# A change to a kernel

A Trainium2 kernel in raw Bass. Each change is traced through the code before it is run; then its result is given, and at the end why.

## The inputs

From the reference program:

~~~python
D_MODEL = 1024
BATCH = 1
SEQ = 512
DEPTH = 1
GRID_W = 64
ATT_HEADS = 8
ATT_KV_HEADS = 2
ATT_HEAD_DIM = 64
ATT_WIDTH = ATT_HEADS * ATT_HEAD_DIM
ATT_KV_WIDTH = ATT_KV_HEADS * ATT_HEAD_DIM
ROPE_AXIS_DIM = ATT_HEAD_DIM // 2
ROPE_THETA = 10000.0
Q_BLOCK = 128
HG_HEADS = 4
HG_F_DIM = 128
HG_I_DIM = 128
HG_F_WIDTH = HG_HEADS * HG_F_DIM
HG_WIDTH = HG_HEADS * HG_I_DIM
HG_CHUNK = 64
MIN_FORGET = 1e-6
N_BRANCHES = 2
N_EXPERTS = 16
EC_CAPACITY_FACTOR = 2
EXPERT_FF = 2048
NORM_EPS = 1e-6
IN_SPLITS = (ATT_WIDTH, ATT_KV_WIDTH, ATT_KV_WIDTH,
             HG_F_WIDTH, HG_F_WIDTH, HG_F_WIDTH,
             HG_WIDTH, HG_WIDTH,
             N_BRANCHES * D_MODEL)
IN_WIDTH = sum(IN_SPLITS)
D_MIX = D_MODEL
C_CONV = D_MIX // 2
C_POOL = D_MIX - C_CONV
CONV_HEADS = 8
CONV_WIDTH = 31
POOL_WINDOWS = (2, 4, 8, 16)
N_POOL_GROUPS = len(POOL_WINDOWS)
POOL_GROUP = C_POOL // N_POOL_GROUPS
D_IN = 2 * C_CONV + C_POOL
RMS_EPS = 1e-6
LN_EPS = 1e-5
def setup_inputs(seed=0):
    out = dict(first_inputs(seed))
    for name, value in second_inputs(seed + 1).items():
        if name != "x":
            out[name + "_2"] = value
    return out
def setup_inputs(seed=0):
    import zlib
    import numpy as np
    out = dict(_drawn_inputs(seed))
    spreads = {}
    factors = {'ada_b': 4.084,
     'norm_mix_w': 8.0,
     'norm_ffn_w': 7.7,
     'q_norm_w': 8.0,
     'k_norm_w': 8.0,
     'hg_norm_w': 8.0,
     'b_in_2': 57.424,
     'b_dw_2': 115.526,
     'ln_b_2': 200.0,
     'g_mix_2': 8.0,
     'ln_g_2': 64.0,
     's_pool_2': 8.0,
     'g_ffn_2': 8.0}
    for name, (base, spread) in spreads.items():
        noise = np.random.default_rng([zlib.crc32(name.encode()), seed]).standard_normal(out[name].shape)
        drawn = base * np.exp(spread * noise) if base else spread * noise
        out[name] = __import__('jax').numpy.asarray(drawn.astype(out[name].dtype))
    for name, factor in factors.items():
        out[name] = (out[name] * factor).astype(out[name].dtype)
    return out
~~~

## The kernel

This version passes the check below. Parts that the changes do not touch are left out, as marked.

~~~python
from contextlib import ExitStack
import numpy as np
import concourse.bass as bass
from concourse import mybir
F32 = mybir.dt.float32
F32R = mybir.dt.float32r
U32 = mybir.dt.uint32
ALU = mybir.AluOpType
ACT = mybir.ActivationFunctionType
AX = mybir.AxisListType.X
S, D, TC = 512, 1024, 4
BASE = 16512
KD = D // 128
NE, CAP, FF = 16, 64, 2048
# ... lines 15 to 22 left out
for _n, _w in (("ident", 128), ("ones", 128), ("tri", 128), ("o512", 128), ("iota", 64), ("popc", 64),
# ... lines 24 to 26 left out
NCST = _o
VEC = {}
_o = 0
for _n, _w in (("nmw", 8), ("nfw", 8), ("qn", 1), ("kn", 1), ("lb", 8), ("hgw", 1), ("bin", 12), ("wdw", 124),
               ("bdw", 4), ("lng", 4), ("lnb", 4), ("spool", 4), ("gmix", 8), ("gffn", 8), ("c", 8),
               ("wr", 128), ("wpool", 512), ("eps6", 1), ("eps5", 1)):
    VEC[_n] = (_o, _w)
    _o += _w
NVEC = _o
NSMALL = 960
W, NR0 = 2048, 6
HEAD = -(-(NCST + NVEC + NSMALL) // 8) * 8 + 2048
WORK = HEAD + NR0 * W
AR = 52992
O_CST, O_VEC, O_SMALL = 0, NCST, NCST + NVEC
GATE1, GATE2 = HEAD - 2048, HEAD - 1024
HT = WORK
# ... lines 44 to 46 left out
PT = Q0 + 1024
# ... lines 48 to 59 left out
assert KC + 1024 <= AR
# ... lines 61 to 65 left out
XS2, H2T = PT, HT + 4096
# ... lines 67 to 69 left out
HIDT, XET = X + 4096, X + 5120
OH, OHW, OHWT = GATE1, GATE1 + 512, O_SMALL + NSMALL - 512
NEAR = CST["tri"][0]
DEAD = O_CST + CST["rot"][0]
SLOT = [HEAD + W * i for i in range(NR0)] + [HT + W * (i + 3) for i in range(3)] + [HT, HT + W] + [XET + 1024 + W * i for i in range(5)] + [DEAD]
SLOT += [HGT, PT + 3072]
SLOT += [YE, YE + W, YE + 2 * W, HT + 2 * W]
assert O_CST == 0 and SG == DEAD
assert YE + 3 * W == XET
SCR2 = X + 4096
assert XS2 + 4096 <= YE and SLOT[15] + W <= AR and SLOT[18] + W <= X and DEAD + W <= NCST
# ... lines 81 to 86 left out
assert DG + 4096 <= X
# ... lines 88 to 91 left out
HIDO = WORK
TQ = HIDO + FT * 512
XHO = TQ + 2048
assert XHO + 4096 <= X
WO = X + 4096
XLO = WO + 8192
assert XLO + 4096 <= AR
def ring_plan():
    keys = [("ada", k) for k in range(8)]
    for pr in range(2):
        keys += [("hq", pr), ("hf", pr, 0), ("hf", pr, 1), ("hv", pr), ("hg", pr)]
        if pr == 0:
            keys += [("at", n) for n in range(3)]
    slots = [2, 1, 3, 0, 4, 5, 1, 0] + [3 + i % 3 for i in range(len(keys) - 8)]
    more = [("bg", h, br) for h in range(2) for br in range(2)]
    for i, key in enumerate([("cb", 0), ("cb", 1), ("c0", 2), ("c1", 2), ("cb", 2), ("c0", 3), ("c1", 3), ("cb", 3)]):
        more += [key, ("ada", 8 + 2 * i), ("ada", 9 + 2 * i)]
    n = len(keys) - 8
    for key in more:
        slots.append(17 + key[1] % 2 if key[0] == "ada" else 3 + n % 3)
        n += key[0] != "ada"
    i = more.index(("c0", 3))
    keys += more[:i] + [("wo", 0)] + more[i:] + [("wo", i) for i in range(1, 4)]
    slots.insert(len(slots) - len(more) + i, 16)
    slots += [4, 5, 0]
    pairs = ((13, 14), (11, 12), (7, 8), (2, 3), (4, 5), (9, 10), (0, 1), (22, 6))
    ex = []
    for k in range(KD):
# ... lines 120 to 143 stand in the diff
    uses, plan = {}, {}
    before = {}
    for key, room in zip(keys, slots):
        both = room if isinstance(room, tuple) else (room,)
        s = both[0]
        uses[s] = uses.get(s, 0) + (2 if key[0] == "cb" else 1)
        plan[key] = (s, uses[s], [before[i] for i in both if i in before], both)
        for i in both:
            before[i] = key
    return plan
def weave(*gens, until=None):
    gens = [g if isinstance(g, tuple) else (g, 1) for g in gens]
    while gens:
        for g in list(gens):
            for _ in range(g[1]):
                try:
                    next(g[0])
                except StopIteration:
                    gens.remove(g)
                    if g[0] is until:
# ... lines 164 to 169 left out
    def __init__(self, e, sem):
        self.e, self.sem, self.n = e, sem, 0
    def __call__(self, ins):
        ins.then_inc(self.sem, 1)
        self.n += 1
        self.e.wait_ge(self.sem, self.n)
SEMS = (
    "l_vec l_cst l_x l_ab l_out "
    "own_act own_dve p_zero a_c d_small d_ada "
    "r_a r_d sc1 t_pe t_d t_a ac_pe "
    "hp_pe hp_sg hp_sn hp_v hp_q hp_f gt_pe gt_s gt_d "
    "lv_pe lv_dg lv_kc lv_st lv_cp lv_c128 lv_c256 lv_sq lv_ln lv_rs lv_o1 lv_og "
    "ap_pe ap_sq ap_n ap_ln ap_rs ap_w ap_r ap_s ap_c ap_q ap_k ap_v ap_va "
    "at_s at_m at_e at_p at_t at_c at_av at_o bg_pe bg_a "
    "mg_ga mg_gb mg_pa mg_pb mg_sa mg_sb mg_a mg_b mg_m ar_pe ar_a ad_d "
    "wo_pe wo_t wo_x rt_pe rt_e rt_d "
    "x_g x_oh x_xa x_xd x_ow x_ot x_oc x_gu x_sl x_hd x_ht x_hc x_dn x_ym x_cb x_ca "
    "fx_h fx_l fw_h fw_l pads dg i2_pe gl_sg gl_u cv_pe cv_d pw_in pw_o po_pe po_y ln_pe dv sqv ln_a y_d y_a "
    "o2_pe o2_x sx_h sx_l fs_h fs_l ff_pe ff_s ff_m hs_h hs_l dn_pe dn_e fin_x fin_a fin_o"
).split()
def build(nc, t, out):
    with ExitStack() as ctx:
        parts = []
        for name, start, end in (("stay", 0, HEAD), ("ring", HEAD, WORK), ("work", WORK, AR)):
            parts.append((start, end, nc.alloc_sbuf_tensor_at(name, [128, end - start], F32, offset=BASE + 4 * start)))
        PS = ctx.enter_context(nc.psum_tensor("ps", [128, 8, 512], F32))
        s = {n: ctx.enter_context(nc.semaphore(n)) for n in SEMS}
        ring = [ctx.enter_context(nc.semaphore(f"r{i}")) for i in range(len(SLOT))]
        plan = ring_plan()
        got = {key: (ring[slot], 16 * use) for key, (slot, use, _, _) in plan.items()}
        def area(rows, o, n):
            for start, end, tensor in parts:
                if start <= o < end:
                    assert o + n <= end
                    return tensor[rows, o - start:o - start + n]
        def at(o, n):
            return area(slice(0, 128), o, n)
        def rows(a, b, o, n):
            return area(slice(a, b), o, n)
        def raw(o, dims):
            b = at(o, 1)
            return bass.AP(b.tensor, b.offset, [b.ap[0]] + [list(d) for d in dims])
        def raw_ps(bk, o, dims):
            b = PS[:, bk, o:o + 1]
            return bass.AP(b.tensor, b.offset, [b.ap[0]] + [list(d) for d in dims])
        def bank(b, n=512, o=0):
            return PS[:, b, o:o + n]
        def cst(n):
            return at(O_CST + CST[n][0], CST[n][1])
        def vec(n):
            return at(O_VEC + VEC[n][0], VEC[n][1])
        def vcol(n, i):
            return at(O_VEC + VEC[n][0] + i, 1)
        small_top = [O_SMALL]
        def small(n):
            o = small_top[0]
            small_top[0] += n
            assert small_top[0] <= OHWT
            return o
        def piece(key, k=8):
            return at(SLOT[plan[key][0]], W).rearrange("p (k n) -> p k n", k=k)
        def flat(key):
            return at(SLOT[plan[key][0]], W)
# ... lines 233 to 244 stand in the diff
        WL = [part(f"wl{i}", WO + 6144 - 2048 * i, 2048) for i in range(2)]
        HH0 = part("hh0", SLOT[5], 2048)
        FH, FL = part("fh", SLOT[0], 4096), part("fl", HT, 4096)
        FWH = [part("fwh0", SLOT[2], 2048), part("fwh1", GATE1, 2048), part("fwh2", PB + 512, 1024), part("fwh3", SGH, 1024)]
        FWL = {i: part(f"fwl{i}", SLOT[i], 2048) for i in (3, 4, 5)}
        MGL = part("mgl", MG, 4096)
        WOH = [part("woh0", SLOT[8], 2048)[:, :], FWH[0][:, :], FH[:, 2048:4096], FWL[3][:, :]]
        WOL = [part("wol0", SLOT[16], 2048)[:, :], FWL[4][:, :], FWL[5][:, :], FH[:, 0:2048]]
        YH = part("yh", DG, 4096)
        YCL, YPL = part("ycl", YC, 2048), part("ypl", YP, 2048)
        O2H = [part("o2h0", SLOT[14], 2048)[:, :], part("o2h1", GATE1, 2048)[:, :], FWH[0][:, :], FWL[3][:, :]]
        O2L = [part("o2l0", SLOT[13], 2048)[:, :], part("o2l1", SLOT[15], 2048)[:, :], FH[:, 0:2048], FH[:, 2048:4096]]
        def y_raw(k):
            return at(YC + 512 * k if k < 4 else YP + 512 * (k - 4), 512)
        def y_low(k):
            return YCL[:, 512 * k:512 * k + 512] if k < 4 else YPL[:, 512 * (k - 4):512 * (k - 4) + 512]
        hidf = part("hidf", HIDO, FT * 512, F32)
        csg, cact = small(8), small(8)
        lbe, lbr, lbs, lbv, oml = small(8), small(8), small(8), small(8), small(8)
        st1, st2, st3, st4, fin = small(8), small(8), small(8), small(8), small(8)
# ... lines 265 to 274 left out
        r16 = lambda o: raw(o, [(1, 4), (0, 16)])
        diag = lambda hh: raw(PT + 2048 * hh, [(640, 4), (1, 128)])
# ... lines 277 to 292 left out
        w_in, w2c = t["w_in"], t["w_in_2"]
        def source(key):
            kind = key[0]
            if kind == "ada":
                j, k = key[1] // 8, key[1] % 8
                if j == 0:
                    c0, r0 = 1024 * (1 - k // 4), 256 * (k % 4)
                    return t["ada_w"][r0:r0 + 256, c0:c0 + 1024].rearrange("(b p) n -> p b n", p=128)
                return t["ada_w"][k * 128:(k + 1) * 128, j * 2048:(j + 1) * 2048]
            if kind in ("hq", "hv", "hg"):
                return col(w_in, {"hq": 3, "hv": 9, "hg": 11}[kind] + key[1])
            if kind == "hf":
                return col(w_in, 5 + 2 * key[2] + key[1])
            if kind == "at":
                return col(w_in, key[1])
            if kind == "bg":
                return col(w_in, 13 + 4 * key[2] + key[1])
            if kind in ("c0", "c1"):
                return col(w_in, (13 if kind == "c0" else 17) + key[1])
            if kind in ("wo", "o2"):
# ... lines 313 to 323 stand in the diff
            if kind == "ed2":
                r0 = 512 * key[2]
                return t["w_exp_down"][key[1], r0:r0 + 512, :].rearrange("(p q) n -> p (q n)", q=4)
            if kind == "i2":
                return col(w2c, key[1])
            f = key[1]
            if f < 22:
                return col(t["w_up_2" if f % 2 else "w_gate_2"], f // 2)
            n = f - 22
            return t["w_down_2"][n * 256:(n + 1) * 256, :].rearrange("(k p) n -> p k n", p=128)
        def rooms_of(key):
            kind = key[0]
            if kind == "ada" and key[1] < 8:
# ... lines 337 to 343 stand in the diff
            return piece(key, 4 if kind in ("wo", "o2") else 8)
        T2_BANKS = (2, 3, 4, 5, 6, 7, 0, 1)
        FS_O2, FS0 = 4, 8
        SXH_O2, SXL_O2, SX0 = 8, 8, 16
        Y_ORDER = (7, 6, 0, 1, 2, 3, 5, 4)
        I2 = {3: 3, 1: 4, 2: 7, 0: 8, 5: 10, 4: 12}
        def last_reader(key):
            kind = key[0]
            if kind == "ada":
                return s["d_ada"], key[1] + 1
            if kind in ("hq", "hf", "hv"):
                return s["hp_pe"], 8 * key[1] + {"hq": 2, "hv": 8}.get(kind, 4 + 2 * key[-1])
            if kind == "hg":
                return s["gt_pe"], 2 * key[1] + 2
            if kind == "at":
                return (s["ap_pe"], 2 * key[1] + 2) if key[1] < 2 else (s["ap_v"], 1)
            if kind == "bg":
                return s["bg_pe"], 4 * key[1] + 2 * key[2] + 2
            if kind == "c0":
                return s["mg_ga"], 2 * key[1] - 2
            if kind == "c1":
                return s["mg_gb"], 2 * key[1] - 2
            if kind == "cb":
# ... lines 367 to 374 stand in the diff
            if kind == "ed":
                return s["x_dn"], 8 * key[1] + key[2] + 1
            if kind == "i2":
                return s["i2_pe"], I2[key[1]]
            if kind == "o2":
                return s["o2_pe"], 4 * (key[1] // 2) + 4
            return s["fs_l"], FS0 + key[1] + 1
        halves = []
        for pr in range(2):
            for key in [("hq", pr), ("hf", pr, 0), ("hf", pr, 1), ("hv", pr), ("hg", pr)] + ([("at", n) for n in range(3)] if pr == 0 else []):
                halves += [(key, 0), (key, 1)]
        halves += [(("bg", x // 4, x // 2 % 2), x % 2) for x in range(8)]
        for half in (2, 3):
            halves += [(("c0", half), 0), (("c0", half), 1), (("c1", half), 0), (("c1", half), 1)]
        half_no = {h: n for n, h in enumerate(halves)}
        MERGE = half_no[("c0", 2), 0]
        BG = half_no[("bg", 0, 0), 0]
        def hi_room(n):
            return n % 4 if n < BG else n % 2 if n < MERGE else (4, 5, 0, 1)[(n - MERGE) % 4]
        def hi_before(n):
# ... lines 395 to 412 left out
        def half_views(n):
# ... lines 414 to 416 left out
            lo = FWL[plan[key][0]][:, :].rearrange("p (k n) -> p k n", k=8)[:, :, 128 * j:128 * j + 128]
# ... lines 418 to 433 left out
        def _(e):
            opened = set()
            for key, (slot, _, before, both) in plan.items():
# ... lines 437 to 447 left out
                if key[0] in ("eg", "eu", "ed") and slot not in opened:
                    assert both == (slot,)
# ... lines 450 to 468 left out
                if key[0] == "cb":
                    for i, n in enumerate(("w_branch_att", "w_branch_hg")):
                        src = t[n][:, 256 * key[1]:256 * key[1] + 256].rearrange("(k p) n -> p k n", p=128)
                        e.dma_start(piece(key)[:, 4 * i:4 * i + 4, :], src).then_inc(ring[slot], 16)
                elif key[:2] == ("ed", NE - 1):
                    r0, c0 = 512 * (key[2] % 4), 512 * (key[2] // 4)
                    src = t["w_exp_down"][NE - 1, r0:r0 + 512, c0:c0 + 512].rearrange("(k p) n -> p k n", p=128)
                    e.dma_start(piece(key, 4), src).then_inc(ring[slot], 16)
                else:
                    e.dma_start(rooms_of(key), source(key)).then_inc(ring[slot], 16)
        @block.tensor
        def _(e):
# ... lines 481 to 483 left out
                        each(k)
                    i = e.matmul(bank(bk), piece(key)[:, off + k, 128 * j:128 * j + 128], rhs(k), start=(k == 0), stop=(k == (last or nk) - 1))
                return i
            def split_ready(n):
                e.wait_ge(s["fw_l"], n + 1)
            def dense_w(bk, key, j, ks=range(8), each=None):
                n = half_no[key, j]
                _, hi, lo = half_views(n)
                if ks[0] == 0:
                    split_ready(n)
                for k in ks:
                    if each is not None:
                        each(k)
                    x = slice(512 * k, 512 * k + 512)
                    e.matmul(bank(bk), hi[:, k, :], FH[:, x], start=(k == 0), stop=False)
                    e.matmul(bank(bk), hi[:, k, :], FL[:, x], start=False, stop=False)
                    i = e.matmul(bank(bk), lo[:, k, :], FH[:, x], start=False, stop=(k == 7))
                return i
            def dense_tok(bk, key, tc, n, lhs, o=0, c0=0):
# ... lines 503 to 513 stand in the diff
                    bk = banks[k % 4]
                    for c in range(TC):
                        if k == 0:
                            e.wait_ge(*ready(c))
                        if c == 0:
                            free(k)
                        i = e.transpose(bank(bk, 128, 128 * c), at(xs + 1024 * c + 128 * k, 128), ident)
                    i.then_inc(done, 1)
                    if behind is not None:
                        behind(k)
            e.wait_ge(s["l_cst"], 16)
            e.wait_ge(s["d_small"], 1)
            e.wait_ge(*got["ada", 0])
            for i in range(8):
                for b in range(2):
                    e.matmul(bank(7, 1, 8 + i), piece(("ada", 0), 2)[:, b, 128 * i:128 * i + 128], at(cact + b, 1), start=(i + b == 0), stop=False)
            e.wait_ge(s["d_ada"], 4)
            for i in range(8):
                p = e.matmul(bank(7, 1, 8 + i), at(ACC + 1024 + 128 * i, 128), ones[:, 0:1], start=False, stop=(i == 7))
            p.then_inc(s["ac_pe"], 1)
            def turn_1(k, c):
                return e.transpose(bank(k, 128, 128 * c), at(XS + 1024 * c + 128 * k, 128), ident)
# ... lines 536 to 542 left out
            for i in range(8):
                p = e.matmul(bank(7 - i // 4, 1, i), at(ACC + 128 * i, 128), ones[:, 0:1], start=True, stop=True)
# ... lines 545 to 553 left out
            def hg_proj(pr):
                for g in range(8):
# ... lines 556 to 575 left out
                    else:
# ... lines 577 to 580 left out
                        lo = FWL[plan[key][0]]
# ... lines 582 to 613 left out
            def at_proj():
# ... lines 615 to 627 left out
                for tc in range(TC):
                    p = e.transpose(bank(1, 128, 128 * tc), at(TMP + 1024 + 128 * tc, 128), ident)
# ... lines 630 to 640 left out
            def hg_levels(pr):
# ... lines 642 to 653 left out
                for li, h in enumerate(LEVELS):
                    for hh in range(2):
# ... lines 656 to 658 left out
                        for c in range(TC):
                            o = 512 * hh + 128 * c
                            p = e.matmul(bank(bk, 128, 128 * c), at(KC + o, 128), raw(QQ + o, [(2 * h, 64 // h), (1024 + h, 2), (1, h)]),
# ... lines 662 to 714 left out
            def attention():
# ... lines 716 to 730 left out
                def turn_p(n):
# ... lines 732 to 736 left out
                    for jc in range(TC):
                        p = e.transpose(bank(6, 128, 128 * jc), at(PB + 512 * (n % 3) + 128 * jc, 128), ident)
# ... lines 739 to 771 left out
            def ada_row(acc, n, bk):
                e.matmul(bank(bk), ones, at(acc + n, 512), start=True, stop=True).then_inc(s["ar_pe"], 1)
            for d in range(8):
                half, j = d // 2, d % 2
                b0 = 4 * (d % 2)
                if d >= 4:
                    k0, k1 = ("c0", half), ("c1", half)
# ... lines 779 to 789 left out
                kb = ("cb", half)
# ... lines 791 to 844 left out
            for a in range(2):
                for tc in range(TC):
                    u = 4 * a + tc
                    wo_free(u)
                    for k in range(KD):
# ... lines 850 to 852 left out
                        if u == 0:
                            e.wait_ge(s["sx_l"], k + 1)
                        o, w = 512 * k + 128 * tc, slice(512 * (k % 4), 512 * (k % 4) + 512)
                        e.matmul(bank(u % 6), FL[:, o:o + 128], WOH[q][:, w], start=(k == 0), stop=False)
                        e.matmul(bank(u % 6), FL[:, o:o + 128], WOL[q][:, w], start=False, stop=False)
                        p = e.matmul(bank(u % 6), MGL[:, o:o + 128], WOH[q][:, w], start=False, stop=(k == KD - 1))
                    p.then_inc(s["wo_pe"], 1)
                    second_gate(u)
            def logits(k):
                e.wait_ge(*turned_k(2, k))
                g = 32 * (k % 4)
                return e.matmul(PS[g:g + 16, 2, :], at(O_VEC + VEC["wr"][0] + 16 * k, 16), at(H2T + 512 * k, 512), start=(k < 4), stop=(k >= 4))
            def t2_free(k):
                if k in (4, 5):
                    e.wait_ge(s["ar_a"], 4)
                    e.wait_ge(s["ad_d"], 2)
                else:
                    e.wait_ge(s["wo_t"], {0: 3, 1: 4, 2: 5, 3: 6, 6: 7, 7: 8}[k])
            for c in range(TC):
                e.wait_ge(*normed(2, c))
# ... lines 873 to 879 stand in the diff
                i = logits(k)
            i.then_inc(s["rt_pe"], 1)
            def logits_by_token():
                for tc in range(TC):
                    p = e.matmul(bank(5, 16, 16 * tc), at(WKT + 128 * tc, 128), at(rst, 16), start=True, stop=True)
                p.then_inc(s["rt_pe"], 1)
            def by_token():
                for tc in range(TC):
                    p = e.transpose(bank(5, 16, 16 * tc), rows(0, 16, WKT + 128 * tc, 128), rows(0, 16, O_CST, 16))
                p.then_inc(s["rt_pe"], 1)
            e.wait_ge(s["rt_d"], 1)
            logits_by_token()
            e.wait_ge(s["rt_d"], 3)
            for tc in range(TC):
                p = e.transpose(PS[0:16, 4, 128 * tc:128 * tc + 128], at(aff + 16 * tc, 16), ident)
            p.then_inc(s["rt_pe"], 1)
            e.wait_ge(s["rt_d"], 4)
            by_token()
            e.wait_ge(s["rt_d"], 5)
            for back in range(TC):
                p = e.matmul(bank(4, 64 - 16 * back, 16 * back), tri if back == 0 else ones, at(mskT, 64 - 16 * back), start=(back == 0), stop=(back == 3))
            p.then_inc(s["rt_pe"], 1)
            def hidden(ex, fb, q):
                if ex == NE - 1:
                    return rows(64, 128, SG + 512 * fb + 128 * q, 128)
                return rows(64, 128, SG + 512 * fb, 512).rearrange("p (i a) -> p i a", a=4)[:, :, q]
            def gather(p, ks=range(KD)):
                if ks[0] == 0:
                    e.wait_ge(s["x_oh"], p + 1)
                for k in ks:
                    if k == 0 and p > 0:
                        e.wait_ge(s["x_xa"], 4 * p)
                    if k == 0 and p == 0:
                        e.wait_ge(s["rt_d"], 6)
# ... lines 914 to 920 stand in the diff
            def weights_back(p):
                e.wait_ge(s["x_ow"], p + 1)
                e.wait_ge(s["x_hc"], 8 * p + 4)
                for c in range(TC):
                    i = e.transpose(bank(7, 128, 128 * c), at(OHW + 128 * c, 128), ident)
                i.then_inc(s["x_ot"], 1)
            def combine(p, tc):
                if tc == 0:
                    e.wait_ge(s["x_oc"], p + 1)
                    e.wait_ge(s["x_ym"], 4 * p + 4)
                    e.wait_ge(s["x_xd"], 4 * p + 8)
                for dh in range(2):
                    if tc == 0:
                        e.wait_ge(s["x_hc"], 8 * p + 7 + dh)
                    else:
                        e.wait_ge(s["x_ca"], 8 * p + 2 * tc - 1 + dh)
                    e.matmul(bank(6 + dh), at(OHWT + 128 * tc, 128), at(YE + 512 * dh, 512), start=True, stop=True).then_inc(s["x_cb"], 1)
            def combine_half(st):
                if st == 0:
                    e.wait_ge(s["x_oc"], NE // 2)
                e.wait_ge(s["x_ym"], 32 + 2 * st)
                for tc in range(TC):
                    m = 4 * st + tc
                    if m < 2:
                        e.wait_ge(s["x_hc"], 4 * NE - 1 + m)
# ... lines 946 to 948 left out
            def last_down(turn_up):
                e.wait_ge(s["x_ym"], 2 * NE - 2)
                e.wait_ge(s["x_xa"], 2 * NE)
                for n in range(8):
                    key = ("ed", NE - 1, n)
                    e.wait_ge(*got[key])
                    st = n // 4
                    if n < 4:
                        e.wait_ge(s["x_hc"], 4 * NE - 3 + n)
# ... lines 958 to 968 left out
            for ex in range(NE):
                z, p = ex % 2, ex // 2
                for k in range(KD):
                    if (ex, k) == (0, 1):
                        gather(0, range(5, KD))
                    if z == 0:
                        e.wait_ge(s["x_xa" if k < 4 else "x_xd"], 4 * p + k % 4 + 1)
                    if (ex, k) == (NE - 1, 4):
                        weights_back(p)
                    for fb in range(4):
                        if k == 0 and ex > 0:
                            e.wait_ge(s["x_hd"], 4 * ex - 3 + fb)
                        for gu, kind in ((0, "eg"), (1, "eu")):
                            key, weights = expert_piece(kind, ex, k)
# ... lines 983 to 986 left out
                            if (fb == 3 and k < KD - 1) or (k == KD - 1 and gu == 1):
# ... lines 988 to 990 left out
                if z == 1:
                    if p + 1 < NE // 2:
                        gather(p + 1)
                        weights_back(p)
                def turn_up(fb):
                    e.wait_ge(s["x_hd"], 4 * ex + fb + 1)
                    if fb >= 2:
                        e.wait_ge(s["x_hc"], 4 * ex + fb - 1)
# ... lines 999 to 1002 left out
                    elif fb == 0 and (z == 0 or p + 1 < NE // 2):
                        e.wait_ge(s["x_xd"], 4 * (p + z) + 4)
                    elif fb == 0:
                        e.wait_ge(s["x_hc"], 4 * ex - 1)
                    for q in range(4):
                        i = e.transpose(bank(6 + fb % 2, 64, 64 * q), hidden(ex, fb, q), rows(64, 128, O_CST + 64, 64))
# ... lines 1009 to 1011 left out
                if ex == NE - 1:
                    last_down(turn_up)
                    break
                for n in range(8):
                    key, weights = expert_piece("ed", ex, n)
                    e.wait_ge(*got[key])
                    if n % 2 == 0:
                        e.wait_ge(s["x_hc"], 4 * ex + n // 2 + 1)
                        if n in (2, 4):
                            turn_up(1 + n // 2)
                    if n == 0 and ex > 0:
                        e.wait_ge(s["x_ym"], 2 * ex)
# ... lines 1024 to 1035 left out
            for c in range(TC):
                e.wait_ge(*normed(3, c))
                for k in range(6):
                    if c == 0:
                        t3_free(k)
                    i = e.transpose(bank(k, 128, 128 * c), at(XS3 + 1024 * c + 128 * k, 128), ident)
                    if c == TC - 1:
                        i.then_inc(s["t_pe"], 1)
            for k in (6, 7):
                t3_free(k)
                for c in range(TC):
                    i = e.transpose(bank(k, 128, 128 * c), at(XS3 + 1024 * c + 128 * k, 128), ident)
# ... lines 1048 to 1106 left out
            for a in range(2):
                for tc in range(TC):
                    u = 4 * a + tc
                    o2_free(u)
                    for n, k in enumerate(Y_ORDER):
# ... lines 1112 to 1121 left out
                        p = e.matmul(bank(bk), y_low(k)[:, o:o + 128], O2H[q][:, w], start=False, stop=(n == KD - 1))
# ... lines 1123 to 1126 left out
            for c in range(TC):
                e.wait_ge(*normed(4, c))
                for k in (2, 3, 4, 5, 6, 7, 0, 1) if c == 0 else range(KD):
                    if c == 0:
                        t4_free(k)
                    i = e.transpose(bank(k, 128, 128 * c), at(XS4 + 1024 * c + 128 * k, 128), ident)
                    if c == TC - 1:
                        i.then_inc(s["t_pe"], 1)
            def dense_3(bk, i, j, ks=range(KD)):
                for k in ks:
# ... lines 1137 to 1139 left out
                    p = e.matmul(bank(bk), WL[i][:, o:o + 128], XH[:, x], start=False, stop=(k == KD - 1))
                return p
            for n in range(FT // 2):
                for gu in range(2):
                    f = 2 * n + gu
                    for j in range(2):
# ... lines 1146 to 1148 left out
                        if u == 0:
                            for k in range(KD):
# ... lines 1151 to 1155 left out
                            dense_3(1, 0, 1, [KD - 1]).then_inc(s["ff_pe"], 1)
# ... lines 1157 to 1198 left out
        def _(e):
# ... lines 1200 to 1242 left out
            for k in range(KD):
# ... lines 1244 to 1293 left out
            def at_proj():
# ... lines 1295 to 1312 left out
                for kv in range(2):
                    for half in range(2):
                        e.activation(rows(64 * half, 64 * half + 64, KDUP + 512 * kv, 512), rows(64 * kv, 64 * kv + 64, o2, 512),
                                     ACT.Copy).then_inc(s["ap_k"], 1)
                yield
            def hg_levels(pr):
# ... lines 1319 to 1324 left out
                for li, h in enumerate(LEVELS):
# ... lines 1326 to 1332 left out
                    e.activation(raw(KC, [(h, 2), (2 * h, 512 // h), (1, h)]),
                                 raw(KK, [(1024 + h, 2), (2 * h, 512 // h), (1, h)]), ACT.Copy).then_inc(s["lv_kc"], 1)
                    yield
                for hh in range(2):
                    e.wait_ge(s["lv_pe"], 26 * pr + 17 + hh)
                    for par in range(2):
                        m = e.activation(raw(PT + 2048 * hh + (128, 512)[par], [(1280, 2), (1, 128)]),
# ... lines 1340 to 1342 left out
                for hh in range(2):
                    for dr in range(2):
                        u = 18 + 2 * hh + dr
                        e.wait_ge(s["lv_pe"], 26 * pr + u + 1)
                        e.activation(raw(PT + 2048 * hh + 1024 * dr + 256 * (1 - dr), [(512, 2), (1, 256)]),
# ... lines 1348 to 1490 left out
            turned(2, T2_BANKS,
# ... lines 1492 to 1503 left out
            for ex in range(NE):
                z, p = ex % 2, ex // 2
                if ex == NE - 1:
                    expert_weights_back(p)
                for fb in range(4):
                    e.wait_ge(s["x_gu"], 18 * ex + 15 + fb)
                    e.activation(rows(64, 128, SG + 512 * fb, 512), PS[0:64, fb, :], ACT.Silu).then_inc(s["x_sl"], 1)
                if z == 1:
                    if p + 1 < NE // 2:
                        gather(p + 1)
                        expert_weights_back(p)
                for fb in range(4):
                    e.wait_ge(s["x_ht"], 4 * ex + fb + 1)
# ... lines 1517 to 1527 left out
            turned(3, range(KD), lambda k, src: e.activation(xn(k), src, ACT.Copy, scale=vcol("gmix", k)), lambda: None)
# ... lines 1529 to 1591 left out
            for k in range(KD):
# ... lines 1593 to 1633 left out
        def _(e):
# ... lines 1635 to 1638 left out
            def ada_step(i, acc):
                k = i % 8
                e.wait_ge(*got["ada", i])
                if i < 8:
                    o = acc + 1024 * (1 - i // 4)
# ... lines 1644 to 1651 left out
                if i in (8, 16):
                    m = e.tensor_scalar(at(acc, 2048), flat(("ada", i)), at(cact, 1), None, ALU.mult)
                else:
                    m = e.scalar_tensor_tensor(out=at(acc, 2048), in0=flat(("ada", i)), scalar=at(cact + k, 1), in1=at(acc, 2048),
                                               op0=ALU.mult, op1=ALU.add)
                if k == 7:
                    own(m)
                    e.wait_ge(s["l_ab"], 16 * (i // 8) + 16)
                    m = e.tensor_tensor(rows(0, 1, acc, 2048), rows(0, 1, acc, 2048), rows(0, 1, ADAB, 2048), ALU.add)
# ... lines 1661 to 1698 left out
            for k in range(KD):
# ... lines 1700 to 1772 left out
            def hg_levels(pr):
                yield
                tcur, tnext, tn = TTA, TTB, 1024
                for li, h in enumerate(LEVELS + (128,)):
# ... lines 1777 to 1787 left out
                    e.tensor_tensor(raw(QQ, [(1024 + h, 2), (2 * h, nb), (1, h)]), raw(QQ, [(1024 + h, 2), (2 * h, nb), (1, h)]),
                                    raw(tcur + 1, [(tn - 1, 2), (2, nb), (0, h)]), ALU.mult)
                    e.tensor_tensor(raw(KK, [(2 * h, nb), (1, h)]), raw(KK, [(2 * h, nb), (1, h)]),
                                    raw(tcur + tn + 1, [(2, nb), (0, h)]), ALU.mult)
                    e.tensor_tensor(raw(KK + 1024 + h, [(2 * h, nb), (1, h)]), raw(KK + 1024 + h, [(2 * h, nb), (1, h)]),
                                    raw(tcur, [(2, nb), (0, h)]), ALU.mult).then_inc(s["lv_st"], 1)
                    if h < 128:
                        e.tensor_tensor(at(tnext, tn), raw(tcur, [(2, tn)]), raw(tcur + 1, [(2, tn)]), ALU.mult).then_inc(own.sem, 1)
# ... lines 1796 to 1798 left out
                        for hh in range(2):
# ... lines 1800 to 1803 left out
                            mask = raw(O_CST + CST["lev"][0] + 128 * li, [(0, 4), (1, 128)]).bitcast(U32)
# ... lines 1805 to 1873 left out
            for d in range(8):
                if d < 4:
                    half, j = d // 2, d % 2
                    s0, s1 = rooms(4 * half + j), rooms(4 * half + 2 + j)
# ... lines 1878 to 1917 left out
            def norm_2(c):
                if c == 0:
                    e.wait_ge(s["mg_pb"], 8)
                rms(2, X, XS2, st2, (c,), lambda c: e.wait_ge(s["wo_x"], 5 + c))
            for u in range(8):
# ... lines 1923 to 1933 left out
                if u == 1:
                    e.wait_ge(s["ac_pe"], 5)
                    e.scalar_tensor_tensor(out=at(sc2, 8), in0=bank(7, 8), scalar=1.0, in1=vec("nfw"),
# ... lines 1937 to 1942 left out
            turned(2, T2_BANKS,
                   lambda k, src: e.tensor_scalar(at(H2T + 512 * k, 512), src, at(sc2 + k, 1), at(sh2 + k, 1), ALU.mult, ALU.add))
            own(e.tensor_reduce(at(rst, 16), raw(O_CST + CST["ident"][0], [(1, 16), (32, 4)]), AX, ALU.add))
# ... lines 1946 to 1969 left out
            hot = lambda o: raw(o, [(128, 4), (64, 2), (1, 64)])
            def one_hot(p):
# ... lines 1972 to 1974 left out
                e.tensor_tensor(hot(OH), raw(O_CST + CST["iota"][0], [(0, 4), (0, 2), (1, 64)]),
                                raw(posf + 2 * p, [(16, 4), (1, 2), (0, 64)]), ALU.is_equal).then_inc(s["x_oh"], 1)
            def weighted(p):
# ... lines 1978 to 1980 left out
                e.tensor_tensor(hot(OHW), hot(OH), raw(aff + 2 * p, [(16, 4), (1, 2), (0, 64)]), ALU.mult).then_inc(s["x_ow"], 1)
            def gathered(p):
                e.wait_ge(s["x_g"], 2 * p + 2)
                for k in range(4, KD):
                    e.tensor_scalar(at(XET + 128 * k, 128), bank(6, 128, 128 * (k - 4)), at(sc2 + k, 1), at(sh2 + k, 1),
                                    ALU.mult, ALU.add).then_inc(s["x_xd"], 1)
            def add_back(p, n):
# ... lines 1988 to 1992 left out
                if p == 0:
                    e.scalar_tensor_tensor(out=xa, in0=at(XS2 + 1024 * tc + 512 * dh, 512), scalar=at(st2 + 4 + tc, 1), in1=bank(6 + dh),
# ... lines 1995 to 1999 left out
            for ex in range(NE):
                z, p = ex % 2, ex // 2
# ... lines 2002 to 2004 left out
                for fb in range(4):
                    e.wait_ge(s["x_sl"], 4 * ex + fb + 1)
                    sg = rows(64, 128, SG + 512 * fb, 512)
                    e.tensor_tensor(sg, sg, PS[64:128, fb, :], ALU.mult).then_inc(s["x_hd"], 1)
                if z == 1 and p + 1 < NE // 2:
                    gathered(p + 1)
                if ex == NE - 1:
                    break
                e.wait_ge(s["x_dn"], 8 * ex + 8)
                if ex == 0:
# ... lines 2015 to 2018 left out
                if z == 0:
                    weighted(p)
                    if p + 1 < NE // 2:
# ... lines 2022 to 2029 left out
            for st in range(2):
                e.wait_ge(s["x_dn"], 8 * (NE - 1) + 4 * st + 4)
# ... lines 2032 to 2043 left out
            turned(3, range(KD), lambda k, src: e.tensor_scalar(xn(k), src, vcol("gmix", k), None, ALU.mult))
            e.wait_ge(*turns(3, 7))
            e.memset(raw(U, [(542, 4), (1, 30)]), 0.0).then_inc(s["pads"], 1)
            e.memset(raw(PSB, [(528, 4), (1, 16)]), 0.0).then_inc(s["pads"], 1)
# ... lines 2048 to 2105 left out
            assert (done[3], done[2], done[0], total[0] + 1) == (45, 77, 104, CONV_AT[1])
# ... lines 2107 to 2143 left out
            for k in range(KD):
# ... lines 2145 to 2188 left out
        def _(e):
# ... lines 2190 to 2197 left out
            for k in range(PE_TAP, 31):
                e.tensor_scalar(at(DG + 128 * (k - PE_TAP), 128), ident, at(O_VEC + VEC["wdw"][0] + 31 + k, 1), None, ALU.mult).then_inc(s["dg"], 1)
def constants():
    p = np.arange(128)
    c = np.zeros((128, NCST), np.float32)
    def put(n, v):
        c[:, CST[n][0]:CST[n][0] + CST[n][1]] = v
    put("ident", np.eye(128))
    put("ones", 1.0)
    put("tri", p[:, None] < p[None, :])
    put("bo64", (p[:, None] // 64 == p[None, :] // 64) / 64.0)
    rot = np.zeros((128, 128))
# ... lines 2210 to 2217 left out
    put("iota", np.arange(64)[None, :])
    tt = np.arange(16)
    put("popc", np.concatenate([w / np.minimum(tt + 1, w) for w in WIN])[None, :])
    f = np.float32
    inv = (f(10000.0) ** (-np.arange(0, 32, 2, dtype=f) / f(32))).astype(f)
    tok = np.arange(S)
    where = np.stack([(tok // 64).astype(f), (tok % 64).astype(f)])
    d = p % 64
    ang = (where[d // 32] * inv[d % 16][:, None]).astype(f)
    put("ropec", np.cos(ang))
    put("ropes", np.sin(ang))
    x = p[:, None] ^ p[None, :]
    put("lev", np.concatenate([x >= h for h in LEVELS], 1))
    return c
_BIG = ["ada_w", "w_in", "w_branch_att", "w_branch_hg", "w_out", "w_exp_gate", "w_exp_up", "w_exp_down",
        "w_in_2", "w_out_2", "w_gate_2", "w_up_2", "w_down_2"]
def kernel(**inputs):
    import concourse.bacc as _bacc
    from concourse.bass_utils import run_bass_kernel_spmd as _run
    g = {n: np.ascontiguousarray(v) for n, v in inputs.items()}
    arrays = {"x": g["x"], "ada_b": g["ada_b"], "g_final_2": g["g_final_2"]}
    for n in _BIG:
        arrays[n] = g[n].reshape(g[n].shape[1:])
    def cols(a, k):
# ... lines 2242 to 2254 stand in the diff
    arrays["vec"] = np.ascontiguousarray(np.concatenate([parts[n] for n in VEC], 1))
    arrays["cst"] = constants()
    nc = _bacc.Bacc("TRN2", target_bir_lowering=False, num_devices=1)
    feed, t = {}, {}
    for n, a in arrays.items():
        feed[f"in_{n}"] = a
        t[n] = nc.dram_tensor(f"in_{n}", a.shape, mybir.dt.from_np(a.dtype), kind="ExternalInput").ap()
    out = nc.dram_tensor("out_0", (1, S, D), F32, kind="ExternalOutput").ap()
    build(nc, t, out)
    r = _run(nc, [feed], core_ids=[0])
    return r.results[0]["out_0"]
~~~

## The check

Each version is built for the chip and then run in the instruction-level simulator with its race detector on. The run must end, and the outputs must be finite and agree with the reference within bounds. A version can fail by a data race, a semaphore race, a deadlock, NaN or inf, wrong values, a read of memory that it has not written, or a refusal by the build. The simulator fills memory that was never written with NaN and refuses most reads of bytes that still belong to an earlier tile. The race detector takes semaphore waits and drains, with what follows from them, as order. Queue order serves between TensorE's matmuls and transposes, except in the row-tile case below; on another engine it does not order a compute instruction's write after an earlier compute instruction's read, whatever the distance. It also counts as data races, when nothing orders them, two engines on one PSUM bank and 32-partition quadrant, reads included; two matmuls from different row tiles of one tiling mode into one bank and quadrant; and two Pool instructions in which different Q7 cores both read or both write the same 16 partitions, the cores being counted from each operand's start partition. A wait on an engine's compute instruction covers its earlier compute instructions. Most reads of SBUF or PSUM bytes last written under another tensor's name are refused, padding included.

## Change 1, to the kernel above

~~~diff
--- before.py
+++ after.py
@@ -120,24 +120,26 @@
         ex += [("eg", 0, k), ("eu", 0, k)]
     ex += [("ed", 0, n) for n in range(8)]
     slots += [13, 14, 11, 12, 7, 8, 2, 3, 4, 5, 9, 10, 21, 16, 0, 1, 22, 6, 15, 19, 20, 13, 14, 11]
-    n = 10
-    for e in range(1, NE):
-        for kk in range(KD // 2):
-            if (e, kk) == (NE - 1, KD // 2 - 1):
-                ex += [("eg", e, 6), ("eu", e, 6), ("eg", e, 7), ("eu", e, 7)]
-                slots += [*pairs[n % 8], *pairs[(n + 1) % 8]]
-            else:
-                ex += [("eg2", e, kk), ("eu2", e, kk)]
-                slots += [pairs[n % 8], pairs[(n + 1) % 8]]
-            n += 2
-        for m in range(4):
-            if e == NE - 1:
-                ex += [("ed", e, 2 * m), ("ed", e, 2 * m + 1)]
-                slots += [*pairs[n % 8]]
-            else:
-                ex += [("ed2", e, m)]
-                slots += [pairs[n % 8]]
-            n += 1
+    for kk in range(KD // 2):
+        ex += [("eg2", 1, kk), ("eu2", 1, kk)]
+        slots += [pairs[(10 + 2 * kk) % 8], pairs[(11 + 2 * kk) % 8]]
+    ex += [("ed2", 1, m) for m in range(4)]
+    slots += [(7, 8), (22, 6), (4, 5), (9, 10)]
+    quads = (((0, 1), (2, 3)), ((11, 12), (13, 14)), ((22, 6), (7, 8)), ((4, 5), (9, 10)))
+    for e in range(2, NE):
+        now, then = (quads[:2], quads[2:])[::1 - 2 * (e % 2)]
+        ex += [("eg4", e, 0), ("eu4", e, 0)]
+        slots += [now[0][0] + now[0][1], now[1][0] + now[1][1]]
+        if e < NE - 1:
+            ex += [("eg4", e, 1), ("eu4", e, 1)]
+            slots += [then[0][0] + then[0][1], then[1][0] + then[1][1]]
+            ex += [("ed2", e, m) for m in range(4)]
+            slots += [*now[0], *now[1]]
+        else:
+            ex += [("eg2", e, 2), ("eu2", e, 2), ("eg", e, 6), ("eu", e, 6), ("eg", e, 7), ("eu", e, 7)]
+            slots += [*then[0], *then[1][0], *then[1][1]]
+            ex += [("ed", e, n) for n in range(8)]
+            slots += [*now[0][0], *now[0][1], *now[1][0], *now[1][1]]
     tail = [("i2", 3), ("i2", 1), ("o2", 0), ("o2", 1)] + [("i2", c) for c in (2, 0, 5, 4)] + [("o2", 2), ("o2", 3)] + [("ff", f) for f in range(33)]
     slots += [0, 1, 13, 15, 2, 3, 4, 5, 0, 1] + [4, 5, 4, 5] + [f % 5 for f in range(29)]
     keys += ex + tail
@@ -233,12 +235,15 @@
         def twice(key):
             return at(SLOT[plan[key][0]], 2 * W)
         def expert_piece(kind, ex, i):
-            wide = (kind + "2", ex, i // 2)
-            if wide in plan:
-                return wide, at(SLOT[plan[wide][0]] + W * (i % 2), W)
+            for n in (2, 4):
+                wide = (f"{kind}{n}", ex, i // n)
+                if wide in plan:
+                    return wide, at(SLOT[plan[wide][0]] + W * (i % n), W)
             return (kind, ex, i), flat((kind, ex, i))
         def part(name, o, n, dtype=F32R):
             return nc.alloc_sbuf_tensor_at(name, [128, n], dtype, offset=BASE + 4 * o)
+        quad = {SLOT[i]: part(f"quad{i}", SLOT[i], 4 * W, F32) for i in (0, 11, 22, 4)}
+        assert SLOT[4] + 2 * W == SLOT[9] and SLOT[9] + W == SLOT[10] and SLOT[22] + W == SLOT[6] and SLOT[6] + W == SLOT[7] and SLOT[7] + W == SLOT[8]
         ident, ones, tri, iota = cst("ident"), cst("ones"), cst("tri"), cst("iota")
         XH, XL = part("xh", XHO, 4096), part("xl", XLO, 4096)
         WH = [part(f"wh{i}", WO + 2048 * i, 2048) for i in range(2)]
@@ -313,11 +318,14 @@
                 r0, c0 = 512 * (key[1] % 2), 512 * (key[1] // 2)
                 return t["w_out" if kind == "wo" else "w_out_2"][r0:r0 + 512, c0:c0 + 512].rearrange("(k p) n -> p k n", p=128)
             if kind in ("eg", "eu"):
-                r0 = 256 * (key[2] // 2)
-                return t["w_exp_gate" if kind == "eg" else "w_exp_up"][key[1], r0:r0 + 256, :].rearrange("(p a) n -> p a n", a=2)[:, key[2] % 2, :]
+                r0 = 512 * (key[2] // 4)
+                return t["w_exp_gate" if kind == "eg" else "w_exp_up"][key[1], r0:r0 + 512, :].rearrange("(p a) n -> p a n", a=4)[:, key[2] % 4, :]
             if kind in ("eg2", "eu2"):
-                r0 = 256 * key[2]
-                return t["w_exp_gate" if kind == "eg2" else "w_exp_up"][key[1], r0:r0 + 256, :].rearrange("(p a) n -> p (a n)", a=2)
+                r0, a0 = 512 * (key[2] // 2), 2 * (key[2] % 2)
+                return t["w_exp_gate" if kind == "eg2" else "w_exp_up"][key[1], r0:r0 + 512, :].rearrange("(p a) n -> p a n", a=4)[:, a0:a0 + 2, :]
+            if kind in ("eg4", "eu4"):
+                r0 = 512 * key[2]
+                return t["w_exp_gate" if kind == "eg4" else "w_exp_up"][key[1], r0:r0 + 512, :].rearrange("(p a) n -> p (a n)", a=4)
             if kind == "ed":
                 r0, q0 = 512 * (key[2] // 2), 2 * (key[2] % 2)
                 return t["w_exp_down"][key[1], r0:r0 + 512, :].rearrange("(p q) n -> p q n", q=4)[:, q0:q0 + 2, :]
@@ -337,7 +345,11 @@
                 return piece(key, 2)
             if kind in ("ada", "eg", "eu"):
                 return flat(key)
-            if kind in ("eg2", "eu2", "ed2"):
+            if kind in ("eg2", "eu2"):
+                return twice(key).rearrange("p (a n) -> p a n", a=2)
+            if kind in ("eg4", "eu4"):
+                return quad[SLOT[plan[key][0]]][:, :]
+            if kind == "ed2":
                 return twice(key)
             if kind == "ed" or (kind == "ff" and key[1] >= 22):
                 return piece(key, 2)
@@ -367,8 +379,8 @@
                 return s["mg_pb"], 2 * key[1] + 2
             if kind == "wo":
                 return s["wo_pe"], 4 * (key[1] // 2) + 4
-            if kind in ("eg", "eu", "eg2", "eu2"):
-                k = key[2] if len(kind) == 2 else 2 * key[2] + 1
+            if kind in ("eg", "eu", "eg2", "eu2", "eg4", "eu4"):
+                k = key[2] if len(kind) == 2 else 2 * key[2] + 1 if kind[2] == "2" else 4 * key[2] + 3
                 return s["x_gu"], 18 * key[1] + (18 if k == KD - 1 else 2 * k + (1 if kind[:2] == "eg" else 2))
             if kind == "ed2":
                 return s["x_dn"], 8 * key[1] + 2 * key[2] + 2
@@ -503,11 +515,11 @@
                 for k in range(8):
                     i = e.matmul(bank(bk, n, o), lhs(k, tc), piece(key)[:, k, c0:c0 + n], start=(k == 0), stop=(k == 7))
                 return i
-            def every_second(o, k):
-                return raw(o + 256 * (k // 2) + k % 2, [(2, 128)])
+            def every_fourth(o, k):
+                return raw(o + 512 * (k // 4) + k % 4, [(4, 128)])
             def ada_cols(acc, half, bk, o):
                 for i in range(8):
-                    p = e.matmul(bank(bk, 1, o + i), every_second(acc + half * 1024, i), ones[:, 0:1], start=True, stop=True)
+                    p = e.matmul(bank(bk, 1, o + i), every_fourth(acc + half * 1024, i), ones[:, 0:1], start=True, stop=True)
                 return p
             def turn(xs, banks, ready, free, done, behind=None):
                 for k in range(KD):
@@ -873,7 +885,7 @@
                 for k in range(KD):
                     if c == 0:
                         t2_free(k)
-                    i = e.transpose(bank(T2_BANKS[k], 128, 128 * c), every_second(XS2 + 1024 * c, k), ident)
+                    i = e.transpose(bank(T2_BANKS[k], 128, 128 * c), every_fourth(XS2 + 1024 * c, k), ident)
                     if c == TC - 1:
                         i.then_inc(s["t_pe"], 1)
             for k in range(KD):
@@ -914,7 +926,7 @@
                     if k == 4 and p > 0:
                         e.wait_ge(s["x_hc"], 8 * p - 5)
                     for c in range(TC):
-                        i = e.matmul(bank(5 + k // 4, 128, 128 * (k % 4)), every_second(XS2 + 1024 * c, k), at(OH + 128 * c, 128),
+                        i = e.matmul(bank(5 + k // 4, 128, 128 * (k % 4)), every_fourth(XS2 + 1024 * c, k), at(OH + 128 * c, 128),
                                      start=(c == 0), stop=(c == 3))
                     if k % 4 == 3:
                         i.then_inc(s["x_g"], 1)
@@ -2242,13 +2254,13 @@
         return np.ascontiguousarray(a).reshape(k, 128).T
     parts = {
         "nmw": cols(g["norm_mix_w"], 8),
-        "nfw": np.ascontiguousarray(g["norm_ffn_w"]).reshape(4, 128, 2).transpose(1, 0, 2).reshape(128, 8),
+        "nfw": np.ascontiguousarray(g["norm_ffn_w"]).reshape(2, 128, 4).transpose(1, 0, 2).reshape(128, 8),
         "qn": np.concatenate([g["q_norm_w"][0]] * 2)[:, None], "kn": np.concatenate([g["k_norm_w"][0]] * 2)[:, None],
         "lb": cols(g["hg_lower_bounds"], 8), "hgw": cols(g["hg_norm_w"], 1), "bin": cols(g["b_in_2"], 12),
         "wdw": g["w_dw_2"][0].T.reshape(4, 128, 31).transpose(1, 0, 2).reshape(128, 124),
         "bdw": cols(g["b_dw_2"], 4), "lng": cols(g["ln_g_2"], 4), "lnb": cols(g["ln_b_2"], 4),
         "spool": cols(g["s_pool_2"], 4), "gmix": cols(g["g_mix_2"], 8), "gffn": cols(g["g_ffn_2"], 8), "c": cols(g["c"], 8),
-        "wr": g["w_router"][0].reshape(4, 128, 2, 16).transpose(1, 0, 2, 3).reshape(128, 128),
+        "wr": g["w_router"][0].reshape(2, 128, 4, 16).transpose(1, 0, 2, 3).reshape(128, 128),
         "wpool": g["w_pool_2"][0].transpose(1, 0, 2).reshape(128, 512),
         "eps6": np.full((128, 1), 1e-6, np.float32), "eps5": np.full((128, 1), 1e-5, np.float32),
     }
~~~

### Trace

1. The hunks, in order.
- `ring_plan`: experts 2 to 15 get four-slot loads `eg4`/`eu4` on the `quads`. Expert 1 keeps `eg2`/`eu2`, with its `ed2` on (7,8), (22,6), (4,5), (9,10). Expert 15 ends with `eg2`, `eg` and single `ed` loads.
- `expert_piece`: looks for a width of 2, then of 4, and returns a view through `at`.
- New tensors `quad0`, `quad11`, `quad22`, `quad4`: 4W columns of F32 each, plus an adjacency assert.
- `source`: rows are grouped by fours. `rooms_of`: `eg4`/`eu4` go to `quad[...]`, `eg2`/`eu2` are reshaped.
- `last_reader`: the last k of an `eg4` is `4 * key[2] + 3`.
- `every_second` becomes `every_fourth` in `ada_cols`, turn 2 and `gather`; `nfw` and `wr` are re-permuted on the host.

2. Addresses. WORK = HEAD + 6W and HT = WORK.
- Slots 0 to 5 are HEAD to HEAD + 6W.
- Slots 9, 10, 22, 6, 7, 8 are HT + 0W to HT + 5W.
- Slots 11 to 15 follow XET + 1024.

SLOT[4] + 2W = HT = SLOT[9], then SLOT[10] is W later. 22, 6, 7, 8 are consecutive, and so are 0 to 3 and 11 to 14. The assert holds, and each quad is 8192 contiguous columns. The quad at slot 4 crosses from tensor "ring" into "work", so `at(o, 4W)` would trip `assert o + n <= end`. That explains why a separate tensor is named there.

3. Plan, expert 1: pairs[10 % 8 = 2] = (7,8), then (2,3), (4,5), (9,10), (0,1), (22,6), (13,14), (11,12), followed by `ed2` on four pairs. That is eight keys and four keys, with equal slot counts. `twice` on (22,6) covers HT + 2W to HT + 4W, inside "work"; (4,5) ends exactly at WORK, inside "ring".

4. Expert 2 (even): now = quads[:2]. `eg4` k 0-3 is on slots 0-3, `eu4` on 11-14; the second half is on 22,6,7,8 and 4,5,9,10; `ed2` is on (0,1), (2,3), (11,12), (13,14). Expert 3 swaps the two sets. Expert 15 (odd): the first half is on 22.. and 4..; `eg2` on (0,1), `eu2` on (2,3); `eg`/`eu` k=6 on 11 and 12, k=7 on 13 and 14; eight `ed` on 22,6,7,8,4,5,9,10. Keys: 2 + 6 + 8 = 16; slots: 2 + (2 + 2 + 2) + 8 = 16. The counts agree.

5. Can the load queue wait on something behind it? `eg4` (2,0) on 0-3 waits for `eu2` (1,0) and `eg2` (1,2), both earlier in the queue. `ed2` (2,0) on (0,1) waits for `eg4` (2,0), read at k=3, while k 4-7 were already queued. Expert 3's `eg4` on 22.. waits for `eg4` (2,1), all of whose companions are queued ahead. Loads follow consumption order, so no cycle shows on the printed lines.

6. Release counts. Printed increments: `fb == 3 and k < KD - 1` gives two per k for k 0-6, 14; `k == KD - 1 and gu == 1` gives four; total 18. For `eg4` half 0, k = 3: 18ex + 7 for gate, 18ex + 8 for up. For half 1, k = 7: 18ex + 18. These are the last reads. `before` collects every previous key over all four rooms, and `got` counts on the first slot's semaphore, whose earlier uses are already behind a `before`.

7. Lookup for expert 15. k=0: `("eg2", 15, 0)` is absent and `("eg4", 15, 0)` present. k=4: `("eg2", 15, 2)` present. k=6: `("eg2", 15, 3)` and `("eg4", 15, 1)` are absent, so `flat`. For `ed2`, the width 2 is found first; "ed4" never exists. No key is missed.

8. Permutation. Weight partition p, tile k holds row 512(k//4) + 4p + k%4. `every_fourth(o, k)` starts at o + 512(k//4) + k%4 with step 4 and count 128: the same row. k=5, p=127 gives 512 + 508 + 1 = 1021, below 1024. `nfw.reshape(2,128,4).transpose(1,0,2)` puts that row in column 4(k//4) + k%4 = k; `wr` does likewise with 16 wide. The single `eg` uses `[:, key[2] % 4, :]`, and `eg2` uses a0 = 2(key[2] % 2), so all three widths agree. Values are consistent.

9. Are the DMA shapes legal? `eg4`: per partition one run of 4 × 2048 F32, 32 KiB, against [128, 8192] in the quad. `eg2`: [128, 2, 2048] on both sides. Both fit, and descriptor counts are far below the 65,535 per engine in the Trainium skill's DMA page.

10. Under which name are the quad bytes written and read? Write: `return quad[SLOT[plan[key][0]]][:, :]`, issued by `e.dma_start(rooms_of(key), source(key))`; the bytes are then last written under "quad0", "quad11", "quad22" or "quad4". Read: the gate loop takes `key, weights = expert_piece(kind, ex, k)`, and for width 4 that returns `at(SLOT[plan[wide][0]] + W * (i % n), W)`. `at` goes through `area`, which picks from `parts`: "ring" for slot 0, "work" for slots 11 and 22, and "ring" or "work" for slot 4. Does any printed line rewrite those bytes under "ring" between the load and the matmul? None does; the `got` wait only orders the DMA.

11. Do other parts cross names in this way? FH, FWL, WOH and O2H are used through the same part objects in the printed matmuls, and ring pieces are written and read through `at`. The two-slot loads also stay inside `at` (`twice`). Only the four-slot loads write under one name and read under another, and the check states that most such reads are refused.

12. First occurrence: ex = 2, k = 0, gate, slot 0. "quad0" was written by the load of ("eg4", 2, 0); the matmul reads "ring" columns 0 to W. Experts 0 and 1 load through `at` and pass. The matmul lines themselves (983-986) are left out, but they use the `weights` bound just above.

13. Later matters: `last_down` with its moved slots, and the tail on slots 0, 1, 13, 15, are governed by `before` plus waits partly left out; nothing printed contradicts them. They come after expert 2 in any case.

14. Weighing: indices, permutation, release counts and queue order close. The name mismatch is certain on every schedule and is met at expert 2's first gate matmul. The forecast is a refused read of bytes belonging to another tensor.

Verdict before the run: it reads memory that it has not written, or goes out of bounds (chance of passing: 11 in 100).

### Result

The version read memory that it had not written, or went out of bounds.

~~~text
RuntimeError: Attempt to read data for sbuf tensor ring_50 (id: 7) accessed memory that's potentially conflicting with
  - quad0_52 (line 244, 
~~~

## Trying a fix

Step 10 found this: `ring_50` is "ring", read through `at`; `quad0_52`, line 244, is "quad0", under which the load wrote. The message is cut there. The width-4 return of `expert_piece` must view the same quad; it serves all four quads, including the one crossing WORK.

~~~diff
--- before.py
+++ after.py
@@ -239,5 +239,6 @@
                 wide = (f"{kind}{n}", ex, i // n)
                 if wide in plan:
-                    return wide, at(SLOT[plan[wide][0]] + W * (i % n), W)
+                    o, c0 = SLOT[plan[wide][0]], W * (i % n)
+                    return wide, quad[o][:, c0:c0 + W] if n == 4 else at(o + c0, W)
             return (kind, ex, i), flat((kind, ex, i))
         def part(name, o, n, dtype=F32R):
~~~

Loads and gate or up reads of width 4 now share a tensor name, with the same 2048 columns and F32 type. Width 2 and single pieces stay under "ring" and "work" on both sides. No address, wait or count moves. The remaining risk is a fault hidden so far: expert 15 now leaves its last loads on other slots, and the left-out waits of later parts that reuse those bytes may still suit the old plan. Chance of passing: 77 in 100.

The patched version passed the check.

The run confirms that the refusal is gone and that the new slots of expert 15 trouble no later part in the simulator; the patched version was not run on a chip. The patch only quiets the check: the program reads the same bytes after the same waits, and it gives nothing up. "must view the same quad" is too strong: the loads could be written through `at` instead. With `parts` as it is, the load of the quad that crosses WORK would then have to be split in two and its counts adjusted, since `at` refuses a view across WORK. "stay under "ring" and "work"" is false for slot 16 of expert 0, which is in "stay".

## Why change 1 failed

The rule comes from the stated check: most reads of SBUF or PSUM bytes last written under another tensor's name are refused. Before the change each gate or up load of an expert covered one or two slots, and both its destination in `rooms_of` and its reader in `expert_piece` went through `at`, so `area` gave them one name.

On a chip the addresses are identical (`BASE + 4 * o` on both sides) and the `got` wait orders load before read, so this fault harms only the check. The failing version was not run on a chip.

The trace in hindsight. Steps 10 to 12 decided it. Step 12 has a false statement: "the matmul reads "ring" columns 0 to W". W is 2048, the width of the `weights` view; one matmul takes at most 128 stationary or 512 moving columns of it. The plan, the 18 increments per expert, index 1021 and the 16 keys recount correctly. Step 11 covers only printed users of the parts; step 12's matmul lines and part of step 13 were left out. The pass of the patched version settles the doubts of steps 5 to 9 and 13 for the simulator: the plan, `last_reader` and the permutation are kept unchanged.

To carry over. When a change adds a named tensor over SBUF bytes that already have a name, follow the destination of each write to those bytes, a load's included, and its reader's view down to the tensor each resolves to. For most reads, equal addresses and a correct semaphore wait do not satisfy this checker if the names differ.
